# A change to a kernel

A Trainium2 kernel in raw Bass. Each change is traced through the code before it is run; then its result is given, and at the end why.

## The inputs

From the reference program:

~~~python
D_MODEL = 1024
BATCH = 1
SEQ = 256
DEPTH = 2
D_A = 512
CONV_WIDTH = 3
H_B = 4
DK_B = 128
DV_B = 128
D_BK = H_B * DK_B
D_BV = H_B * DV_B
HGRN_CHUNK = 16
G_C = 4
GC_CH = 128
D_C = G_C * GC_CH
SGU_CHUNK = 128
D_FF = 2816
N_EXPERTS = 8
TOP_K = 2
D_FF_EXPERT = 2816
N_DENSE = (DEPTH + 1) // 2
N_MOE = DEPTH // 2
N_IN = 3 * D_A + 2 * D_BK + 2 * D_BV + 2 * D_C + 3 * D_MODEL
EPS = 1e-6
LB_FLOOR = 1e-30
kernel_name = "hybrid_conv_hgrn2_gmlp_moe_adaln"
_drawn_inputs = setup_inputs
def setup_inputs(seed: int = 0) -> dict:
    key = jax.random.key(seed)
    ks = jax.random.split(key, 32)
    f32 = jnp.float32
    def nrm(k, shape, scale):
        return jax.random.normal(k, shape, f32) * scale
    return {
        "x": nrm(ks[0], (BATCH, SEQ, D_MODEL), 1.0),
        "c": nrm(ks[1], (BATCH, D_MODEL), 1.0),
        "ada_w": nrm(ks[2], (DEPTH, D_MODEL, 6 * D_MODEL), D_MODEL ** -0.5),
        "ada_b": nrm(ks[3], (DEPTH, 6 * D_MODEL), 0.02),
        "norm_mix_w": 1.0 + nrm(ks[4], (DEPTH, D_MODEL), 0.02),
        "norm_ffn_w": 1.0 + nrm(ks[5], (DEPTH, D_MODEL), 0.02),
        "w_in": nrm(ks[6], (DEPTH, D_MODEL, N_IN), D_MODEL ** -0.5),
        "conv_w": nrm(ks[7], (DEPTH, CONV_WIDTH, D_A), CONV_WIDTH ** -0.5),
        "hgrn_lb_logits": nrm(ks[8], (DEPTH, D_BK), 0.5),
        "hgrn_norm_w": 1.0 + nrm(ks[9], (DEPTH, D_BV), 0.02),
        "sgu_norm_w": 1.0 + nrm(ks[10], (DEPTH, D_C), 0.02),
        "sgu_w": nrm(ks[11], (DEPTH, G_C, SGU_CHUNK, SGU_CHUNK), SGU_CHUNK ** -0.5),
        "sgu_b": 1.0 + nrm(ks[12], (DEPTH, G_C, SGU_CHUNK), 0.1),
        "w_br_a": nrm(ks[13], (DEPTH, D_A, D_MODEL), D_A ** -0.5),
        "w_br_b": nrm(ks[14], (DEPTH, D_BV, D_MODEL), D_BV ** -0.5),
        "w_br_c": nrm(ks[15], (DEPTH, D_C, D_MODEL), D_C ** -0.5),
        "w_o": nrm(ks[16], (DEPTH, D_MODEL, D_MODEL), D_MODEL ** -0.5),
        "ffn_w1": nrm(ks[17], (N_DENSE, D_MODEL, D_FF), D_MODEL ** -0.5),
        "ffn_w3": nrm(ks[18], (N_DENSE, D_MODEL, D_FF), D_MODEL ** -0.5),
        "ffn_w2": nrm(ks[19], (N_DENSE, D_FF, D_MODEL), D_FF ** -0.5),
        "moe_router_w": nrm(ks[20], (N_MOE, D_MODEL, N_EXPERTS), D_MODEL ** -0.5),
        "moe_router_b": nrm(ks[21], (N_MOE, N_EXPERTS), 0.01),
        "moe_w1": nrm(ks[22], (N_MOE, N_EXPERTS, D_MODEL, D_FF_EXPERT), D_MODEL ** -0.5),
        "moe_w3": nrm(ks[23], (N_MOE, N_EXPERTS, D_MODEL, D_FF_EXPERT), D_MODEL ** -0.5),
        "moe_w2": nrm(ks[24], (N_MOE, N_EXPERTS, D_FF_EXPERT, D_MODEL), D_FF_EXPERT ** -0.5),
        "final_norm_w": 1.0 + nrm(ks[25], (D_MODEL,), 0.02),
    }
def setup_inputs(seed=0):
    import zlib
    import numpy as np
    out = dict(_drawn_inputs(seed))
    spreads = {}
    factors = {'hgrn_lb_logits': 3.821,
     'hgrn_norm_w': 14.009,
     'sgu_norm_w': 17.71,
     'moe_router_b': 33.455,
     'final_norm_w': 7.944,
     'norm_ffn_w': 3.29}
    for name, (base, spread) in spreads.items():
        noise = np.random.default_rng([zlib.crc32(name.encode()), seed]).standard_normal(out[name].shape)
        drawn = base * np.exp(spread * noise) if base else spread * noise
        out[name] = __import__('jax').numpy.asarray(drawn.astype(out[name].dtype))
    for name, factor in factors.items():
        out[name] = (out[name] * factor).astype(out[name].dtype)
    return out
~~~

## The kernel

This version passes the check below. Parts that the changes do not touch are left out, as marked.

~~~python
from contextlib import ExitStack
import concourse.bass as bass
from concourse import mybir
P = 128
F32 = mybir.dt.float32
F32R = mybir.dt.float32r
I32 = mybir.dt.int32
U32 = mybir.dt.uint32
U8 = mybir.dt.uint8
ALU = mybir.AluOpType
ACT = mybir.ActivationFunctionType
AX_X = mybir.AxisListType.X
T = 256
TT = T // P
D = 1024
KD = D // P
HB = 4
FF = 2816
NF = FF // P
NE = 8
DEPTH = 2
EPS = 1e-6
LB_FLOOR = 1e-30
NLEV = 9
CAP = 104
# ... lines 26 to 31 stand in the diff
HEAD_GROUPS = ["f", "q", "ab", "ac", "ah", "i", "v", "u", "g"]
BRANCHES = ["a", "c", "b"]
ADA_B, C_ROW, LB_ROW, NA_ROWS = 0, 96, 104, 112
NMIX, NFFN, CONV, HNW, SNW, NB_ROWS = 0, 16, 32, 56, 64, 72
PIECE = 1024
GROUPS = [list(range(4 * g, min(4 * g + 4, NF))) for g in range(-(-NF // 4))]
HID_PIECES = [8 if len(g) == 4 else 4 for g in GROUPS]
HID = sum(HID_PIECES)
NPC = HID + NF
RAW = 11
SPL = 6
AHEAD = SPL - 1
# ... lines 44 to 52 left out
assert sum(FFN_TAKE) == KD * len(FFN_ADA)
FFN_SUMS = {next(p for p in range(NF // 2) if sum(FFN_TAKE[:p + 1]) >= KD * (n + 1)) + 1: s
            for n, s in enumerate(FFN_ADA)}
# ... lines 56 to 61 stand in the diff
def unit_plan():
    plan = [(("x", j), "A") for j in range(4)] + [(("vec", 0), "A")]
    for l in range(DEPTH):
# ... lines 65 to 68 left out
        for b in BRANCHES:
            plan += [((l, "gate" + b, j), "A") for j in range(4)]
            plan += [((l, "y" + b, j), "D") for j in range(4)]
        plan += [((l, "wo", j), "D") for j in range(4)]
        if l == 0:
# ... lines 74 to 80 stand in the diff
    for l in range(DEPTH):
        plan += [((l, "norm1"), "A")]
        if l == 0:
            plan += [(("ada", 1), "D"), (("ada", 0), "D")]
# ... lines 85 to 94 left out
UNITS = unit_plan()
EVENTS = event_plan()
UNIT_AT = {k: n for n, (k, _) in enumerate(UNITS)}
EVENT_AT = {k: n for n, (k, _) in enumerate(EVENTS)}
def unit_signals():
    used = direct = 0
    signal = {}
    for key, _ in UNITS:
        kind = key[1] if len(key) == 3 and isinstance(key, tuple) else key[0]
        if kind in ("i", "v", "ffn"):
            used += 4 if key[-1] % 2 == 0 else 0
            signal[key] = ("used", used, used)
        elif kind in HEAD_GROUPS or kind in ("gatea", "gateb", "gatec", "wo", "ya", "yb", "yc"):
            used += 1 if kind[0] == "y" else 2
            signal[key] = ("used", used, used)
        else:
            direct += 1
# ... lines 112 to 118 stand in the diff
    def section():
        s = next(sections)
        return [(("ada", k), "ada_w", s // 6, k * P, (s % 6) * D, PIECE) for k in range(KD)]
    for k, (zero, one) in enumerate(zip(section(), section())):
        use = ("mod", k // 2) if k % 2 else ("ada1", k)
        out += [zero, (use,) + one[1:]]
    for l in range(DEPTH):
# ... lines 126 to 135 left out
        for b in BRANCHES:
            gates = [("split", "w_in", l, q * 512, GATE0[b] + 256 * j, 256) for j in range(4) for q in range(2)]
# ... lines 138 to 176 left out
def emptied(plan, upto, who):
    return sum(1 for _, w in plan[:upto + 1] if w == who)
def program(nc, x, c, ada_w, ada_b, norm_mix_w, norm_ffn_w, w_in, conv_w, lb_logits, hgrn_norm_w,
# ... lines 180 to 182 left out
    with ExitStack() as ctx:
        def sb(name, shape, dt=F32):
            return ctx.enter_context(nc.sbuf_tensor(name, shape, dt))
        def sem(name):
            return ctx.enter_context(nc.semaphore(name))
        psU = [ctx.enter_context(nc.psum_tensor(f"psU{i}", [P, 512], F32)) for i in range(4)]
        psA = [ctx.enter_context(nc.psum_tensor(f"psA{i}", [P, 512], F32)) for i in range(4)]
        T_BANKS = [psA[2 * (EVENT_AT["gather0"] % 2) + j] for j in range(2)]
        Y_BANKS = [psA[2 * ((EVENT_AT["gather0"] + 1) % 2) + j] for j in range(2)]
# ... lines 192 to 194 left out
        with ExitStack() as dense:
            hS = dense.enter_context(nc.sbuf_tensor("hS", [P, 2, KD, T], F32R))
            merged = dense.enter_context(nc.sbuf_tensor("merged", [P, KD, T], F32))
# ... lines 198 to 203 left out
        work = sb("work", [P, 10, 1024])
# ... lines 205 to 213 left out
        ident = sb("ident", [P, P])
        ones = sb("ones", [P, P])
        tri = sb("tri", [P, P])
        rstd = sb("rstd", [P, T])
        vst = sb("vst", [P, 8])
        early = sb("early", [P, 4])
        eps = sb("eps", [P, 1])
        small = sb("small", [P, 16])
        iotas = sb("iotas", [P, 2, P], I32)
        rtw = sb("rtw", [P, KD, NE])
        rtb = sb("rtb", [P, NE])
# ... lines 225 to 233 stand in the diff
        FB, KB, QB, GB, QT, KT, ITOK, AB, AC, AH = (work[:, j, :] for j in range(10))
        VTOK, UB, GS, YB, OSQ, OSD = AB, AC, KB, FB, KT, QT
        hidden0 = work[:, 0:6, :].rearrange("p a b -> p (a b)")[:, 0:NF * T].rearrange("p (f t) -> p f t", t=T)
        xrow = sig[:, :, :].rearrange("p a b -> p (a b)").rearrange("p (t d) -> p t d", t=TT)
        stackA = merged[:, 0, 0:P]
        stackB = merged[:, 1, 0:P]
        wrow = AC.rearrange("p (l g s) -> p l g s", l=DEPTH, g=HB)
        htok = work[:, 0:2, :]
# ... lines 242 to 253 stand in the diff
        s_fw = sem("finalw_loaded")
        s_out = sem("out_stored")
# ... lines 256 to 262 left out
        s_unit = sem("unit_ready")
        s_uA = sem("act_unit_emptied")
        s_uD = sem("dve_unit_emptied")
        s_ev = sem("event_ready")
        s_eA = sem("act_event_emptied")
# ... lines 268 to 276 left out
        s_v = sem("dve_step")
# ... lines 278 to 284 left out
        s_yl = sem("branch_input_low")
        s_mh = sem("merged_high")
# ... lines 287 to 313 stand in the diff
            (stackA[ADA_B:ADA_B + 96, :], ada_b.rearrange("l (r p) -> (l r) p", p=P)),
            (stackA[C_ROW:C_ROW + KD, :], c.rearrange("b (r p) -> (b r) p", p=P)),
# ... lines 316 to 330 left out
        def _(sp):
# ... lines 332 to 351 left out
            for pos, (_, name, l, row, col, cols) in enumerate(PIECES):
# ... lines 353 to 355 left out
                src = tensors[name][l, row:row + k * P, col:col + cols].rearrange("(k p) n -> p k n", p=P)
                sp.dma_start(raw[:, pos % RAW, :].rearrange("p (k n) -> p k n", k=k), src) \
                    .then_inc(s_raw[pos % RAW], 16)
            def item_sources(e):
                w1, w3 = (w[0, bass.ds(e, 1)].rearrange("a d f -> (a d) f") for w in (moe_w1, moe_w3))
                w2 = moe_w2[0, bass.ds(e, 1)].rearrange("a f d -> (a f) d")
                src = []
# ... lines 363 to 368 left out
            def load_piece(n, k, src):
                slot = (RAW0 + n) % RAW
                sp.dma_start(raw[:, slot, :].rearrange("p (k n) -> p k n", k=k), src).then_inc(s_raw[slot], 16)
            def first_pieces(i, e):
                for n, (k, src) in enumerate(item_sources(e)[:RAW]):
                    sp.lower_ap(src)
                    who, count = low_part(NPC - RAW + n)
                    sp.wait_ge(s_lo[who], (i - 1) * LOWS[who] + (LOW0[who] + count))
                    load_piece(n, k, src)
            def other_pieces(i, e):
                for n, (k, src) in list(enumerate(item_sources(e)))[RAW:]:
                    sp.lower_ap(src)
                    who, count = low_part(n - RAW)
                    sp.wait_ge(s_lo[who], i * LOWS[who] + (LOW0[who] + count))
                    load_piece(n, k, src)
# ... lines 384 to 389 stand in the diff
            other_pieces(NE - 1, NE - 1)
            sp.wait_ge(s_items, 1)
            n_items = sp.value_load(nitem[0:1, 0:1], min_val=NE, max_val=MAXI)
# ... lines 393 to 397 left out
            for tt in range(TT):
                sp.wait_ge(s_fin, tt + 1)
                sp.dma_start(out[0, tt * P:(tt + 1) * P, :], oacc[:, tt, :]).then_inc(s_out, 16)
            sp.wait_ge(s_out, 16 * TT)
        @block.gpsimd
        def _(pool):
            step = 0
            def link(ins):
                nonlocal step
                step += 1
                ins.then_inc(s_pool, 1)
                pool.wait_ge(s_pool, step)
# ... lines 410 to 427 left out
            def low(n):
                pool.wait_ge(s_hi, n + 1)
                pool.tensor_tensor(split[:, n % SPL, 1, :], raw[:, SPLIT_POS[n] % RAW, :],
                                   split[:, n % SPL, 0, :].bitcast(F32), ALU.subtract).then_inc(s_lo["G"], 1)
            for n in range(NSPLIT):
                if n == (NSPLIT + 2 * NF) // 2:
                    pool.wait_ge(s_ev, EVENT_AT[(0, "o")] + 1)
                    pool.memset(sc[:, :, :, :], 0.0).then_inc(s_sc, 1)
                if LOW[n][0] == "G":
                    low(n)
            pool.wait_ge(s_unit, SIGNAL["mod", 10][1])
# ... lines 439 to 445 stand in the diff
            def open_unit(key):
                n = units[0]
                assert UNITS[n][0] == key, (key, UNITS[n])
                if n >= 4:
                    who = UNITS[n - 4][1]
                    pe.wait_ge(s_uA if who == "A" else s_uD, emptied(UNITS, n - 4, who))
                units[0] += 1
                return psU[n % 4]
            def open_event(key):
                n = events[0]
                assert EVENTS[n][0] == key, (key, EVENTS[n])
                if n >= 2:
                    who = EVENTS[n - 2][1]
                    pe.wait_ge(s_eA if who == "A" else s_eD, emptied(EVENTS, n - 2, who))
                events[0] += 1
                return psA[2 * (n % 2)], psA[2 * (n % 2) + 1]
            def mm(o, a, b, start, stop):
                return pe.matmul(o, a, b, start=start, stop=stop, skip_group_check=True)
# ... lines 464 to 493 left out
            def project_rows(key):
                banks = [open_unit(key(tt)) for tt in range(TT)]
# ... lines 496 to 634 left out
            def dense_ffn():
                for pair in range(NF // 2):
                    banks = [open_unit(("ffn", 2 * pair + m)) for m in range(2)]
# ... lines 638 to 650 left out
                for key in ("down0", "down1"):
                    banks = open_event(key)
# ... lines 653 to 691 left out
            for j in range(4):
# ... lines 693 to 697 left out
                last.then_inc(s_unit, 1)
            pe.wait_ge(s_small, 16 * len(stacks))
            bank = open_unit(("vec", 0))
            pe.transpose(bank[:, 0:NA_ROWS], stackA[0:NA_ROWS, :], ident[0:NA_ROWS, 0:NA_ROWS])
            pe.transpose(bank[:, NA_ROWS:NA_ROWS + NB_ROWS], stackB[0:NB_ROWS, :],
                         ident[0:NB_ROWS, 0:NB_ROWS]).then_inc(s_unit, 1)
# ... lines 704 to 714 stand in the diff
                    if tt == 0:
                        pe.wait_ge(s_hh, 3 * KD // 2 + k // 2 + 1)
                    last = mm(bank[:, tt * NE:(tt + 1) * NE], merged[:, k, tt * P:(tt + 1) * P], rtw[:, k, :],
                              k == 0, k == KD - 1)
            last.then_inc(s_unit, 1)
# ... lines 720 to 725 left out
            mm(bank[:, 2 * NE:3 * NE], ones[:, :], route[:, 0, NE:2 * NE], False, True).then_inc(s_unit, 1)
            for key, src in (("htok", merged), ("xtok", xT)):
                for j in range(4):
                    bank = open_unit((key, j))
                    tt, half = j // 2, j % 2
# ... lines 731 to 733 left out
                    last.then_inc(s_unit, 1)
            pe.wait_ge(s_gw, 1)
            for j in range(2):
# ... lines 737 to 739 left out
                last.then_inc(s_unit, 1)
            def gather(banks):
                for m in range(KD):
                    for tt in range(TT):
# ... lines 744 to 760 stand in the diff
            pe.wait_ge(s_items, 1)
            n_items = pe.value_load(nitem[0:1, 0:1], min_val=NE, max_val=MAXI)
            with pe.Fori(0, n_items) as i:
                def piece(n, stationary, outs):
# ... lines 765 to 770 left out
                    last.then_inc(s_used, 1)
                def turn(g):
                    pe.wait_ge(s_hrow, i * len(GROUPS) + (g + 1))
                    if g >= 2:
                        pe.wait_ge(s_hlo, i * len(GROUPS) + (g - 1))
                    for m in range(len(GROUPS[g])):
                        last = pe.transpose(T_BANKS[g % 2][:, m * CAP:(m + 1) * CAP],
                                            sig[0:CAP, 2 + g % 2, m * P:(m + 1) * P], ident[0:CAP, 0:CAP])
                    last.then_inc(s_turn, 1)
                n = 0
                for g, tiles in enumerate(GROUPS):
# ... lines 782 to 790 stand in the diff
                        per = PIECE // width
                        for q in range(KD // per):
                            piece(n, lambda xs, k: xE[:, xs, k, :],
                                  [(o, q * per + kk, slice(kk * width, (kk + 1) * width),
                                    q == 0 and kk == 0, q == KD // per - 1 and kk == per - 1) for kk in range(per)])
                            n += 1
# ... lines 797 to 823 stand in the diff
        def _(act):
            step = [0]
            def link(ins):
                step[0] += 1
                ins.then_inc(s_a, 1)
                act.wait_ge(s_a, step[0])
            split_now = [0]
            def high_parts(upto):
                for n in range(split_now[0], min(upto, NSPLIT)):
                    pos = SPLIT_POS[n]
                    act.wait_ge(s_raw[pos % RAW], 16 * (pos // RAW + 1))
                    if n >= SPL:
                        act.wait_ge(s_used, n - SPL + 1)
                    copy(split[:, n % SPL, 0, :], raw[:, pos % RAW, :]).then_inc(s_hi, 1)
                split_now[0] = max(split_now[0], min(upto, NSPLIT))
            def unit(key):
                kind, count, used = SIGNAL[key]
                upto = used + AHEAD
                if "gate" in str(key):
                    upto = min(upto, SIGNAL[key[0], key[1], 3][2] + 4)
                elif key[0] == "ffn":
                    upto = min(used + 4, SIGNAL["ffn", NF - 1][2])
                if used:
                    high_parts(upto)
                act.wait_ge(s_used if kind == "used" else s_unit, count)
                return psU[UNIT_AT[key] % 4]
# ... lines 850 to 853 left out
            def copy(o, i):
                return act.activation(o, i, ACT.Copy)
# ... lines 856 to 866 left out
            def norm(l, second):
# ... lines 868 to 884 left out
                for k in range(KD):
# ... lines 886 to 889 left out
                    ins = act.activation(dst, merged[:, k, :], ACT.Identity, bias=mod[:, l, sh:sh + 1])
                    if k % 2:
                        ins.then_inc(s_hh, 1)
            def half(buf, j):
                return buf[:, j * 512:(j + 1) * 512]
            def mixer(l):
# ... lines 896 to 899 left out
                for g in HEAD_GROUPS:
                    for j in range(2):
# ... lines 902 to 916 left out
                        if (g, j) == ("g", 0):
                            banks = event((l, "ostat"))
                            std(half(OSD, 0), banks[0][:, :], P)
                            std(half(OSD, 1), banks[1][:, :], P).then_inc(s_eA, 1)
                        if (g, j) == ("u", 0):
                            banks = event((l, "o"))
                            act.activation(half(OSQ, 0), banks[0][:, :], ACT.Square)
                            act.activation(half(OSQ, 1), banks[1][:, :], ACT.Square).then_inc(s_osq, 1)
                for n, b in enumerate(BRANCHES):
                    for j in range(4):
# ... lines 927 to 934 left out
                        if j == 0:
                            act.wait_ge(s_y, 3 * l + {"a": 1, "c": 2, "b": 3}[b])
                            src = {"a": AH, "c": UB, "b": YB}[b]
# ... lines 938 to 945 left out
            for f in range(NF):
                bank = unit(("ffn", f))
                act.activation(sig[:, f % 4, 0:T], bank[:, 0:T], ACT.Sigmoid).then_inc(s_sig, 1)
            mixer(1)
            def item_high(i, n):
                pos = RAW0 + n
                act.wait_ge(s_raw[pos % RAW], i * (16 * NPC // RAW) + 16 * (pos // RAW + 1))
                act.wait_ge(s_used, i * NPC + (USED0 + n - SPL + 1))
                copy(split[:, (NSPLIT + n) % SPL, 0, :], raw[:, pos % RAW, :]).then_inc(s_hi, 1)
# ... lines 955 to 962 stand in the diff
            for j in range(2):
                copy(g2bc[:, j * 512:(j + 1) * 512], unit(("g2", j))[:, :]).then_inc(s_uA, 1)
            def tokens(banks):
                for j in range(2):
                    last = copy(xE[:, 0, 4 * j:4 * j + 4, :].rearrange("p a b -> p (a b)"), banks[j][:, 0:4 * CAP])
                last.then_inc(s_xhi, 1)
            tokens(event("gather0"))
# ... lines 970 to 980 stand in the diff
                    copy(hidE[:, 0, tiles[0]:tiles[-1] + 1, :].rearrange("p a b -> p (a b)"),
                         T_BANKS[g % 2][:, 0:len(tiles) * CAP]).then_inc(s_hhi, 1)
                for n in range(NPC):
                    if n >= first:
# ... lines 985 to 992 stand in the diff
                        tokens(psU[0:2])
# ... lines 994 to 1001 stand in the diff
                std(vst[:, 2 + tt:3 + tt], vst[:, tt:tt + 1], D).then_inc(s_vst, 1)
        @block.vector
        def _(dve):
            step = [0]
            def link(ins):
                step[0] += 1
                ins.then_inc(s_v, 1)
            def settle():
                dve.wait_ge(s_v, step[0])
# ... lines 1011 to 1018 left out
            def unit(key):
                kind, count, used = SIGNAL[key]
                upto = used + AHEAD - 1
                if key[0] in ("ffn", "mod"):
                    upto = min(upto, SIGNAL["ffn", NF - 1][2])
                if used:
                    low_parts(upto)
                dve.wait_ge(s_used if kind == "used" else s_unit, count)
                return psU[UNIT_AT[key] % 4]
            def unit_done(key):
                dve.wait_ge(s_uD, emptied(UNITS, UNIT_AT[key], "D"))
            def event(key):
                n = EVENT_AT[key]
                dve.wait_ge(s_ev, n + 1)
                return psA[2 * (n % 2)], psA[2 * (n % 2) + 1]
            TTN, TS, STT = dve.tensor_tensor, dve.tensor_scalar, dve.scalar_tensor_tensor
# ... lines 1035 to 1041 stand in the diff
            link(TTN(xor, iotas[:, 0, :], iotas[:, 1, :], ALU.bitwise_xor))
            link(TTN(above, iotas[:, 1, :], iotas[:, 0, :], ALU.is_gt))
            settle()
# ... lines 1045 to 1053 left out
            TTN(lbs[:, 1, 1, :], vecs[:, LB_ROW + HB:LB_ROW + 2 * HB], vecs[:, LB_ROW:LB_ROW + HB],
                ALU.subtract).then_inc(s_lbsig, 1)
# ... lines 1056 to 1326 left out
            for f in range(NF):
# ... lines 1328 to 1332 left out
                if f % 2:
                    pair = f // 2
# ... lines 1335 to 1345 left out
            for e in range(2):
                for m in range(4):
                    if m == 0:
                        dve.wait_ge(s_dn, e + 1)
                        banks = [psA[2 * (EVENT_AT[f"down{e}"] % 2) + b] for b in range(2)]
# ... lines 1351 to 1353 left out
                    ins = STT(xT[:, ch, :], banks[m // 2][:, (m % 2) * T:(m % 2 + 1) * T],
# ... lines 1355 to 1371 left out
            for ch in range(KD):
                ins = TS(g2col[:, ch * P:(ch + 1) * P], ones[:, :], mod[:, 1, 40 + ch:41 + ch], None, ALU.mult)
# ... lines 1374 to 1376 left out
            iota8 = small[:, 8:16]
            def pair(row):
                return route[:, row, :].rearrange("p (t e) -> p t e", t=TT)
            SEL, LG, ONE, TWO, GATE, POS, IDX, TMP, CNT = 0, 1, 2, 3, 4, 5, 6, 7, 11
# ... lines 1381 to 1387 left out
            TTN(cur[:, 0:2], mx8[:, :, 0], mx8[:, :, 1], ALU.subtract).then_inc(s_prob, 1)
# ... lines 1389 to 1393 left out
            for tt in range(TT):
                for row, k in ((ONE, 0), (TWO, 1)):
                    link(TS(route[:, row, tt * NE:(tt + 1) * NE], iota8,
# ... lines 1397 to 1444 stand in the diff
            while shift < NO:
                dst = 4 if src == 3 else 3
                settle()
                link(dve.tensor_copy(ov[:, dst, 0:shift], ov[:, src, 0:shift]))
                link(TTN(ov[:, dst, shift:NO], ov[:, src, shift:NO], ov[:, src, 0:NO - shift], ALU.add))
                src, shift = dst, 2 * shift
            settle()
# ... lines 1452 to 1469 stand in the diff
                    last = TTN(x_lo, banks[j][:, 0:4 * CAP], x_hi.bitcast(F32), ALU.subtract)
                last.then_inc(s_xlo, 1)
            def expert_rows():
                for part in range(2):
                    o = slice(part * 512, (part + 1) * 512)
                    last = TTN(ye[0:CAP, o], Y_BANKS[part][0:CAP, :], g2bc[0:CAP, o], ALU.mult)
                last.then_inc(s_ye, 1)
# ... lines 1477 to 1503 stand in the diff
                    dve.wait_ge(s_hhi, i * len(GROUPS) + (g + 1))
# ... lines 1505 to 1558 stand in the diff
        "sgu_norm_w", "sgu_w", "sgu_b", "w_br_a", "w_br_b", "w_br_c", "w_o", "ffn_w1", "ffn_w3", "ffn_w2",
        "moe_router_w", "moe_router_b", "moe_w1", "moe_w3", "moe_w2", "final_norm_w"]
# ... lines 1561 to 1575 left out
~~~

## The check

Each version is built for the chip and then run in the instruction-level simulator with its race detector on. The run must end, and the outputs must be finite and agree with the reference within bounds. A version can fail by a data race, a semaphore race, a deadlock, NaN or inf, wrong values, a read of memory that it has not written, or a refusal by the build. The simulator fills memory that was never written with NaN and refuses most reads of bytes that still belong to an earlier tile.

## Change 1, to the kernel above

~~~diff
--- before.py
+++ after.py
@@ -26,6 +26,7 @@
 JEX = -(-T // CAP) - 1
 REX = (2 * T) // (CAP + 1)
 MAXI = NE + REX
+ROWS = (MAXI + 1) * CAP
 COLS = {n: 512 * c for c, n in enumerate(["ab", "ac", "ah", "q", "f", "i", "g", "u", "v"])}
 GATE0 = {"a": 4608, "b": 5632, "c": 6656}
 NO_LEVEL = [("f", 0), ("f", 1), ("q", 0), ("q", 1), ("i", 1)]
@@ -56,6 +57,7 @@
 G_END = [sum(HID_PIECES[:g + 1]) for g in range(len(GROUPS))]
 G_W1 = [G_END[g] - HID_PIECES[g] // 2 for g in range(len(GROUPS))]
 GATHER_AT = HID + 8
+LAST_TURN = 2
 def low_part(n):
     return "V", n + 1
 LOWS = {"V": NPC, "G": 0}
@@ -74,7 +76,7 @@
             plan += [(("ffn", j), "D") for j in range(NF)] + [(("mod", s), "D") for s in DOWN_ADA]
     plan += [("logits", "D"), ("rank", "D")]
     plan += [(("htok", j), "A") for j in range(4)] + [(("xtok", j), "A") for j in range(4)]
-    plan += [(("g2", j), "A") for j in range(2)] + [("sel0", "gates")]
+    plan += [(("g2", j), "A") for j in range(2)]
     return plan
 def event_plan():
     plan = []
@@ -112,7 +114,7 @@
             signal[key] = ("direct", direct, used)
     return signal, used
 SIGNAL, NSPLIT = unit_signals()
-USED0 = NSPLIT + 1
+USED0 = NSPLIT
 def dense_pieces():
     sections = iter(ADA_ORDER)
     out = []
@@ -225,9 +227,15 @@
         route = sb("route", [P, 12, 2 * NE])
         cur = sb("cur", [P, 8])
         slots = sb("slots", [P, CAP])
-        items = sb("items", [P, MAXI + 1, 2])
+        items = sb("items", [P, MAXI + 1])
         itemi = sb("itemi", [P, MAXI + 1], I32)
         nitem = sb("nitem", [P, 1], I32)
+        prob = sb("prob", [P, 4])
+        rows = sb("rows", [P, 2, 4])
+        rowi = sb("rowi", [P, 2, 4], U32)
+        chunk = sb("chunk", [P, JEX + 1, NE])
+        lastrow = sb("lastrow", [P, 2])
+        stored = sb("stored", [P, 1])
         mx8 = sb("mx8", [P, 2, 8])
         ix8 = sb("ix8", [P, 2, 8], U32)
         ov = sb("ov", [P, 8, NE * JEX])
@@ -242,12 +250,16 @@
         oacc = work[:, 4:6, :]
         ye = work[:, 6, :]
         scf = sc[:, :, :, :].rearrange("p a b c -> p (a b c)")
-        gwT = scf[:, 0:2 * T].rearrange("p (a t) -> p a t", t=T)
+        gwT = scf[:, 0:T]
         sel = scf[:, 2 * T:2 * T + 4 * CAP].rearrange("p (a t s) -> p a t s", a=2, t=TT)
         ada1 = work[:, 9, :]
         g2bc = work[:, 7, :]
         g2col = work[:, 8, :]
         fwbc = adacc[:, :]
+        xrow1 = work[:, 9, :]
+        yg = work[:, 0:4, :]
+        xrows = nc.dram_tensor("token_rows", (ROWS, D), F32, kind="Internal").ap()
+        yrows = nc.dram_tensor("expert_rows", (ROWS, D), F32, kind="Internal").ap()
         s_small = sem("small_loaded")
         s_x = sem("x_loaded")
         s_more = sem("later_small_loaded")
@@ -287,27 +299,36 @@
         s_ml = sem("merged_low")
         s_mg = sem("merged_ready")
         s_sel = sem("selection_ready")
-        s_gw = sem("gate_rows_ready")
+        s_gw = sem("g2_columns_ready")
+        s_fr = sem("final_reciprocal")
         s_items = sem("items_ready")
         s_prob = sem("top2_prob_ready")
-        s_zero = sem("expert_buffers_zeroed")
+        s_zero = sem("zero_rows_ready")
+        s_fill = sem("dram_rows_zeroed")
+        s_idx = sem("row_indices_ready")
+        s_xst = sem("token_rows_scattered")
+        s_xld = sem("expert_tokens_loaded")
+        s_yst = sem("expert_rows_stored")
+        s_allst = sem("other_items_rows_stored")
+        s_ygl = sem("expert_rows_gathered")
+        s_lastg = sem("last_gates_ready")
         s_rt = sem("routing_ready")
         s_fin = sem("final_rows_ready")
         s_raw = [sem(f"piece{i}_loaded") for i in range(RAW)]
         s_hi = sem("act_high_parts")
         s_lo = {"V": sem("dve_low_parts"), "G": sem("pool_low_parts")}
         s_used = sem("pieces_used")
-        s_silu = sem("hidden_sigmoid_rows")
+        s_silu = sem("hidden_silu_rows")
         s_hrow = sem("hidden_rows_ready")
         s_turn = sem("hidden_rows_turned")
         s_hhi = sem("hidden_high_ready")
         s_hlo = sem("hidden_low_ready")
-        s_gath = sem("tokens_gathered")
+        s_gath = sem("next_tokens_turned")
         s_xhi = sem("tokens_high_ready")
         s_xlo = sem("tokens_low_ready")
         s_sct = sem("scatter_results")
         s_add = sem("scatter_added")
-        s_gate = sem("gate_columns_ready")
+        s_gate = sem("last_gates_turned")
         s_ye = sem("expert_rows_ready")
         block = ctx.enter_context(nc.Block())
         stacks = [
@@ -384,6 +405,11 @@
             for n, (k, src) in enumerate(item_sources(0)[:RAW]):
                 released(RAW0 - RAW + n)
                 load_piece(n, k, src)
+            sp.wait_ge(s_zero, 1)
+            for dram in (xrows, yrows):
+                sp.dma_start(dram.rearrange("(a p) d -> p a d", p=CAP),
+                             ye[0:CAP, :].rearrange("p (a d) -> p a d", a=1).to_broadcast([CAP, MAXI + 1, D])) \
+                    .then_inc(s_fill, 16)
             with sp.Fori(0, NE - 1) as e:
                 other_pieces(e, e)
                 first_pieces(e + 1, e + 1)
@@ -439,7 +465,33 @@
             pool.dma_start(fwbc, final_norm_w.rearrange("(a d) -> a d", a=1).to_broadcast([P, D])).then_inc(s_fw, 16)
             pool.wait_ge(s_uD, emptied(UNITS, UNIT_AT[(1, "wo", 3)], "D"))
             pool.memset(ye, 0.0).then_inc(s_zero, 1)
-            pool.memset(gwT[:, 0, :], 0.0).then_inc(s_zero, 1)
+            pool.wait_ge(s_fill, 32)
+            pool.dma_start(yrows[ROWS - 1:ROWS, :], ye[0:1, :]).then_inc(s_yst, 16)
+            pool.wait_ge(s_idx, 1)
+            pool.wait_ge(s_uA, emptied(UNITS, UNIT_AT[("htok", 3)], "A"))
+            for k in range(2):
+                for tt in range(TT):
+                    pool.indirect_dma_start(xrows, bass.IndirectOffsetOnAxis(rowi[:, 0, 2 * k + tt:2 * k + tt + 1], 0),
+                                            htok[:, tt, :], None).then_inc(s_xst, 16)
+            pool.wait_ge(s_xst, 64)
+            pool.dma_start(xrow1[0:CAP, :], xrows[CAP:2 * CAP, :]).then_inc(s_xld, 16)
+            pool.wait_ge(s_items, 1)
+            n_items = pool.value_load(nitem[0:1, 0:1], min_val=NE, max_val=MAXI)
+            with pool.Fori(0, n_items - 1) as i:
+                pool.wait_ge(s_gath, i + 1)
+                pool.dma_start(xrow1[0:CAP, :], xrows.rearrange("(a p) d -> a p d", p=CAP)[bass.ds(i + 2, 1)]
+                               .rearrange("a p d -> (a p) d")).then_inc(s_xld, 16)
+                pool.wait_ge(s_ye, i + 2)
+                pool.dma_start(yrows.rearrange("(a p) d -> a p d", p=CAP)[bass.ds(i, 1)]
+                               .rearrange("a p d -> (a p) d"), ye[0:CAP, :]).then_inc(s_yst, 16)
+            pool.wait_ge(s_yst, n_items * 16)
+            pool.tensor_tensor(stored[:, :], ones[:, 0:1], ones[:, 0:1], ALU.add).then_inc(s_allst, 1)
+            pool.wait_ge(s_allst, 1)
+            for k in range(2):
+                for tt in range(TT):
+                    pool.indirect_dma_start(yg[:, 2 * k + tt, :], None, yrows,
+                                            bass.IndirectOffsetOnAxis(rowi[:, 1, 2 * k + tt:2 * k + tt + 1], 0)) \
+                        .then_inc(s_ygl, 16)
         @block.tensor
         def _(pe):
             units, events, pieces, direct = [0], [0], [0], [0]
@@ -704,11 +756,6 @@
             mixer(0)
             dense_ffn()
             mixer(1)
-            pe.wait_ge(s_zero, 2)
-            pe.wait_ge(s_eA, emptied(EVENTS, EVENT_AT[(1, "norm2")], "A"))
-            for half in range(2):
-                last = mm(Y_BANKS[half][0:CAP, :], gwT[:, 0, 0:CAP], ye[:, half * 512:(half + 1) * 512], True, True)
-            last.then_inc(s_used, 1)
             bank = open_unit("logits")
             for tt in range(TT):
                 for k in range(KD):
@@ -744,17 +791,21 @@
                         last = mm(banks[m // 4][:, (m % 4) * CAP:(m % 4 + 1) * CAP], htok[:, tt, m * P:(m + 1) * P],
                                   sel[:, 0, tt, :], tt == 0, tt == 1)
                 return last
+            def turn_tokens(banks):
+                for m in range(KD):
+                    last = pe.transpose(banks[m // 4][:, (m % 4) * CAP:(m % 4 + 1) * CAP],
+                                        xrow1[0:CAP, m * P:(m + 1) * P], ident[0:CAP, 0:CAP])
+                return last
             def turn_gates(bank):
                 for tt in range(TT):
                     last = pe.transpose(bank[0:CAP, tt * P:(tt + 1) * P], sel[:, 1, tt, :], ident[:, :])
                 return last
             def scatter(j):
                 tt, half = j // 2, j % 2
-                mm(psU[j][:, :], gwT[0:CAP, 0, tt * P:(tt + 1) * P], ye[0:CAP, half * 512:(half + 1) * 512],
+                mm(psU[j][:, :], gwT[0:CAP, tt * P:(tt + 1) * P], ye[0:CAP, half * 512:(half + 1) * 512],
                    True, True).then_inc(s_sct, 1)
             pe.wait_ge(s_sel, 1)
             pe.wait_ge(s_uA, emptied(UNITS, UNIT_AT[("htok", 3)], "A"))
-            turn_gates(open_unit("sel0")).then_inc(s_unit, 1)
             gather(open_event("gather0")).then_inc(s_ev, 1)
             assert (units[0], events[0], pieces[0], direct[0]) == (len(UNITS), len(EVENTS), NSPLIT, len(DIRECT_POS))
             pe.wait_ge(s_uA, emptied(UNITS, len(UNITS), "A"))
@@ -782,9 +833,7 @@
                     width = len(tiles) * P
                     if g == 0:
                         pe.wait_ge(s_xlo, i + 1)
-                    elif g == 1:
-                        pe.wait_ge(s_gate, i + 1)
-                    else:
+                    elif g > 1:
                         pe.wait_ge(s_hrow, i * len(GROUPS) + (g - 1))
                     for which in range(2):
                         o = psU[2 * (g % 2) + which][0:CAP, 0:width]
@@ -797,27 +846,23 @@
                     if g:
                         turn(g - 1)
                 pe.wait_ge(s_ye, i + 1)
-                for j in range(2):
-                    scatter(j)
-                turn(len(GROUPS) - 1)
-                for j in range(2, 4):
-                    scatter(j)
-                pe.wait_ge(s_sel, i + 2)
-                pe.wait_ge(s_add, i * 4 + 1)
-                turn_gates(psU[0]).then_inc(s_sct, 1)
                 for f in range(NF):
+                    if f == LAST_TURN:
+                        turn(len(GROUPS) - 1)
                     if n == GATHER_AT:
-                        pe.wait_ge(s_gate, i + 2)
-                        gather(psU[0:2]).then_inc(s_gath, 1)
+                        pe.wait_ge(s_xld, (i + 1) * 16)
+                        turn_tokens(psU[0:2]).then_inc(s_gath, 1)
                     if f % 4 == 0:
                         pe.wait_ge(s_hlo, i * len(GROUPS) + (f // 4 + 1))
                     piece(n, lambda xs, k: hidE[:, xs, k, :],
                           [(Y_BANKS[half][0:CAP, :], f, slice(half * 512, (half + 1) * 512), f == 0, f == NF - 1)
                            for half in range(2)])
                     n += 1
+            pe.wait_ge(s_xlo, n_items + 1)
+            pe.wait_ge(s_lastg, 2)
+            turn_gates(psU[0]).then_inc(s_gate, 1)
+            pe.wait_ge(s_gate, 2)
             pe.wait_ge(s_ye, n_items + 1)
-            pe.wait_ge(s_gate, n_items + 1)
-            pe.wait_ge(s_xlo, n_items + 1)
             for j in range(4):
                 scatter(j)
         @block.scalar
@@ -955,8 +1000,8 @@
             for n in range(SPL):
                 item_high(0, n)
             act.wait_ge(s_prob, 1)
-            act.activation(cur[:, 2:4], cur[:, 0:2], ACT.Sigmoid)
-            act.activation(cur[:, 4:6], cur[:, 0:2], ACT.Sigmoid, scale=-1.0).then_inc(s_prob, 1)
+            act.activation(prob[:, 0:2], cur[:, 0:2], ACT.Sigmoid)
+            act.activation(prob[:, 2:4], cur[:, 0:2], ACT.Sigmoid, scale=-1.0).then_inc(s_prob, 1)
             for key, dst in (("htok", htok), ("xtok", oacc)):
                 for j in range(4):
                     copy(dst[:, j // 2, (j % 2) * 512:(j % 2 + 1) * 512], unit((key, j))[:, :]).then_inc(s_uA, 1)
@@ -970,11 +1015,11 @@
             act.wait_ge(s_items, 1)
             n_items = act.value_load(nitem[0:1, 0:1], min_val=NE, max_val=MAXI)
             def item(i, first):
-                def sigmoid_rows(g):
+                def silu_rows(g):
                     width = len(GROUPS[g]) * P
                     act.wait_ge(s_used, i * NPC + (USED0 + G_W1[g]))
                     act.activation(sig[0:CAP, g % 2, 0:width], psU[2 * (g % 2)][0:CAP, 0:width],
-                                   ACT.Sigmoid).then_inc(s_silu, 1)
+                                   ACT.Silu).then_inc(s_silu, 1)
                 def tiles_high(g):
                     tiles = GROUPS[g]
                     act.wait_ge(s_turn, i * len(GROUPS) + (g + 1))
@@ -985,8 +1030,8 @@
                         item_high(i, n)
                     for g in range(len(GROUPS)):
                         if n == G_W1[g] - 1 + AHEAD:
-                            sigmoid_rows(g)
-                        if n == (G_END[g + 1] - 1 + AHEAD if g < len(GROUPS) - 1 else HID + AHEAD):
+                            silu_rows(g)
+                        if n == (G_END[g + 1] - 1 + AHEAD if g < len(GROUPS) - 1 else HID + LAST_TURN - 1 + AHEAD):
                             tiles_high(g)
                     if n == GATHER_AT - 1 + AHEAD:
                         act.wait_ge(s_gath, i + 1)
@@ -994,8 +1039,10 @@
             item(0, SPL)
             with act.Fori(1, n_items) as i:
                 item(i, 0)
+            act.wait_ge(s_gate, 1)
+            copy(gwT[0:CAP, :], psU[0][0:CAP, 0:T]).then_inc(s_gate, 1)
             for tt in range(TT):
-                act.wait_ge(s_add, n_items * 4 + (2 * tt + 2))
+                act.wait_ge(s_add, 2 * tt + 2)
                 act.activation(work[:, 8 + tt, :], oacc[:, tt, :], ACT.Square, accum_out=vst[:, tt:tt + 1]).then_inc(s_a, 1)
                 step[0] += 1
                 act.wait_ge(s_a, step[0])
@@ -1035,7 +1082,7 @@
             BV = NA_ROWS
             link(dve.memset(eps[:, :], EPS))
             link(dve.memset(work[:, 4:6, :], 0.0))
-            link(dve.memset(items[:, :, :], 0.0))
+            link(dve.memset(items[:, :], 0.0))
             dve.wait_ge(s_const, 9)
             xor = work[:, 0, 0:P].bitcast(I32)
             above = work[:, 1, 0:P]
@@ -1397,48 +1444,20 @@
                             route[:, IDX, tt * NE + k:tt * NE + k + 1], None, ALU.is_equal))
             settle()
             TTN(route[:, SEL, :], route[:, ONE, :], route[:, TWO, :], ALU.add).then_inc(s_rt, 1)
-            dve.wait_ge(s_prob, 2)
-            for tt in range(TT):
-                o = slice(tt * NE, (tt + 1) * NE)
-                link(TS(route[:, TMP, o], route[:, ONE, o], cur[:, 2 + tt:3 + tt], None, ALU.mult))
-            settle()
-            for tt in range(TT):
-                o = slice(tt * NE, (tt + 1) * NE)
-                link(STT(route[:, GATE, o], route[:, TWO, o], cur[:, 4 + tt:5 + tt], route[:, TMP, o],
-                         ALU.mult, ALU.add))
             dve.wait_ge(s_rt, 1)
             bank = unit("rank")
             link(TTN(route[:, POS, :], bank[:, 0:2 * NE], route[:, SEL, :], ALU.mult))
             dve.tensor_copy(route[:, CNT, 0:NE], bank[:, 2 * NE:3 * NE]).then_inc(s_uD, 1)
-            both = route[:, GATE:POS + 1, :].rearrange("p r (t e) -> p (r t) e", t=TT)
-            picked = route[:, TMP:TMP + 3, :].rearrange("p r e -> p (r e)")[:, 0:4 * NE] \
-                .rearrange("p (r e) -> p r e", e=NE)
-            hot = route[:, 10, 0:NE]
-            def select(row, last, link, settle):
-                if last is not None:
-                    dve.wait_ge(s_sel, last)
-                link(dve.tensor_copy(cur[:, 6:8], row))
-                settle()
-                link(TS(hot, iota8, cur[:, 6:7], None, ALU.is_equal))
-                settle()
-                link(TTN(picked, both, route[:, 10:11, 0:NE].to_broadcast([P, 4, NE]), ALU.mult))
-                settle()
-                link(dve.reduce_sum(cur[:, 0:4], picked, AX_X))
-                settle()
-                link(TS(cur[:, 4:6], cur[:, 2:4], cur[:, 7:8], None, ALU.subtract))
-                settle()
-                for tt in range(TT):
-                    link(TS(sel[:, 0, tt, :], slots[:, :], cur[:, 4 + tt:5 + tt], None, ALU.is_equal))
-                    ins = TS(sel[:, 1, tt, :], slots[:, :], cur[:, 4 + tt:5 + tt], cur[:, tt:tt + 1],
-                             ALU.is_equal, ALU.mult)
-                    if tt == 0:
-                        link(ins)
-                ins.then_inc(s_sel, 1)
-            select(items[:, 0, :], None, link, settle)
+            settle()
+            for tt in range(TT):
+                ins = TS(sel[:, 0, tt, :], slots[:, :], route[:, POS, tt * NE:tt * NE + 1], None, ALU.is_equal)
+                if tt == 0:
+                    link(ins)
+            ins.then_inc(s_sel, 1)
             unit_done("rank")
             NO = NE * JEX
-            link(dve.memset(items[:, MAXI, 0:1], -1.0))
-            link(dve.tensor_copy(items[:, 0:NE, 0], iota8))
+            link(dve.memset(items[:, MAXI:MAXI + 1], -1.0))
+            link(dve.tensor_copy(items[:, 0:NE], iota8))
             for j in range(JEX):
                 link(TS(ov[:, 2, j * NE:(j + 1) * NE], route[:, CNT, 0:NE], float(CAP * (j + 1)), None, ALU.is_gt))
             src, shift = 2, 1
@@ -1452,18 +1471,61 @@
             for r in range(REX):
                 link(STT(ov[:, 5, :], ov[:, src, :], float(r + 1), ov[:, 2, :], ALU.is_equal, ALU.mult))
                 settle()
-                for col in range(2):
-                    link(TTN(ov[:, 6 + col, :], ov[:, 5, :], ov[:, col, :], ALU.mult))
-                settle()
-                for col in range(2):
-                    link(dve.reduce_sum(items[:, NE + r, col:col + 1], ov[:, 6 + col, :], AX_X))
+                link(TTN(ov[:, 6, :], ov[:, 5, :], ov[:, 0, :], ALU.mult))
+                settle()
+                link(dve.reduce_sum(items[:, NE + r:NE + r + 1], ov[:, 6, :], AX_X))
             settle()
-            link(TS(items[:, NE:MAXI, 0], items[:, NE:MAXI, 0], -1.0, None, ALU.add))
+            link(TS(items[:, NE:MAXI], items[:, NE:MAXI], -1.0, None, ALU.add))
             link(TS(nitem[:, :], ov[:, src, NO - 1:NO], float(NE), None, ALU.add))
             settle()
-            dve.tensor_copy(itemi[:, :], items[:, :, 0]).then_inc(s_items, 1)
-            bank = unit("sel0")
-            dve.tensor_copy(gwT[0:CAP, 1, :], bank[0:CAP, 0:T]).then_inc(s_gate, 1)
+            dve.tensor_copy(itemi[:, :], items[:, :]).then_inc(s_items, 1)
+            def row_numbers():
+                link(TS(chunk[:, 0, :], iota8, float(CAP), -1.0, ALU.mult, ALU.add))
+                for j in range(1, JEX + 1):
+                    link(TS(chunk[:, j, :], ov[:, src, (j - 1) * NE:j * NE], float(CAP), float(CAP * (NE - 1 - j) - 1),
+                            ALU.mult, ALU.add))
+                settle()
+                for j in range(JEX, 0, -1):
+                    link(TTN(chunk[:, j, :], chunk[:, j, :], chunk[:, j - 1, :], ALU.subtract))
+                    settle()
+                base = [chunk[:, j:j + 1, :].to_broadcast([P, TT, NE]) for j in range(JEX + 1)]
+                link(TTN(pair(GATE), pair(POS), base[0], ALU.add))
+                settle()
+                for j in range(1, JEX + 1):
+                    link(TS(route[:, TMP, :], route[:, POS, :], float(CAP * j), None, ALU.is_gt))
+                    settle()
+                    link(TTN(pair(TMP), pair(TMP), base[j], ALU.mult))
+                    settle()
+                    link(TTN(route[:, GATE, :], route[:, GATE, :], route[:, TMP, :], ALU.add))
+                    settle()
+                link(TTN(route[:, TMP:TMP + 2, :], route[:, ONE:TWO + 1, :],
+                         route[:, GATE:GATE + 1, :].to_broadcast([P, 2, 2 * NE]), ALU.mult))
+                settle()
+                link(dve.reduce_sum(rows[:, 0, :], route[:, TMP:TMP + 2, :].rearrange("p k (t e) -> p (k t) e", t=TT),
+                                    AX_X))
+                settle()
+                dve.tensor_copy(rowi[:, 0, :], rows[:, 0, :]).then_inc(s_idx, 1)
+            def early_rows():
+                for c in range(2):
+                    link(TS(lastrow[:, c:c + 1], ov[:, src, NO - 1:NO], float(CAP), float(CAP * (NE - 1) - c),
+                            ALU.mult, ALU.add))
+                settle()
+                link(TS(route[:, TMP, 0:4], rows[:, 0, :], lastrow[:, 0:1], None, ALU.is_lt))
+                link(TS(rows[:, 1, :], rows[:, 0, :], -float(ROWS - 1), None, ALU.add))
+                settle()
+                link(TTN(rows[:, 1, :], rows[:, 1, :], route[:, TMP, 0:4], ALU.mult))
+                settle()
+                link(TS(rowi[:, 1, :], rows[:, 1, :], float(ROWS - 1), None, ALU.add))
+                link(TS(route[:, TMP, 4:8], rows[:, 0, :], lastrow[:, 1:2], None, ALU.subtract))
+                dve.wait_ge(s_prob, 2)
+                settle()
+            def last_gates(tt):
+                for k in range(2):
+                    c = 2 * k + tt
+                    link(TS(sel[:, 1, tt, :] if k == 0 else sel[:, 0, tt, :], slots[:, :], route[:, TMP, 4 + c:5 + c],
+                            prob[:, c:c + 1], ALU.is_equal, ALU.mult))
+                settle()
+                TTN(sel[:, 1, tt, :], sel[:, 1, tt, :], sel[:, 0, tt, :], ALU.add).then_inc(s_lastg, 1)
             def tokens_low(banks):
                 for j in range(2):
                     x_hi, x_lo = (xE[:, part, 4 * j:4 * j + 4, :].rearrange("p a b -> p (a b)") for part in range(2))
@@ -1477,27 +1539,15 @@
             dve.wait_ge(s_uA, emptied(UNITS, len(UNITS), "A"))
             dve.wait_ge(s_xhi, 1)
             tokens_low(event("gather0"))
-            dve.wait_ge(s_zero, 2)
             dve.wait_ge(s_items, 1)
             n_items = dve.value_load(nitem[0:1, 0:1], min_val=NE, max_val=MAXI)
-            before = step[0]
-            STEPS = len(GROUPS) + 9
             def item(i, first):
-                n_link = [0]
-                def ilink(ins):
-                    n_link[0] += 1
-                    ins.then_inc(s_v, 1)
-                def isettle():
-                    dve.wait_ge(s_v, i * STEPS + (before + n_link[0]))
                 def hidden_rows(g):
                     width = len(GROUPS[g]) * P
-                    one = psU[2 * (g % 2)][0:CAP, 0:width]
                     three = psU[2 * (g % 2) + 1][0:CAP, 0:width]
                     dve.wait_ge(s_silu, i * len(GROUPS) + (g + 1))
                     s = sig[0:CAP, g % 2, 0:width]
-                    ilink(TTN(s, s, one, ALU.mult))
                     dve.wait_ge(s_used, i * NPC + (USED0 + G_END[g]))
-                    isettle()
                     TTN(sig[0:CAP, 2 + g % 2, 0:width], s, three, ALU.mult).then_inc(s_hrow, 1)
                 def tiles_low(g):
                     tiles = GROUPS[g]
@@ -1505,54 +1555,53 @@
                     h_hi, h_lo = (hidE[:, part, tiles[0]:tiles[-1] + 1, :].rearrange("p a b -> p (a b)")
                                   for part in range(2))
                     TTN(h_lo, T_BANKS[g % 2][:, 0:len(tiles) * CAP], h_hi.bitcast(F32), ALU.subtract).then_inc(s_hlo, 1)
-                def add_rows(j):
-                    dve.wait_ge(s_sct, i * 5 + (j + 1))
-                    o = oacc[:, j // 2, (j % 2) * 512:(j % 2 + 1) * 512]
-                    TTN(o, o, psU[j][:, :], ALU.add).then_inc(s_add, 1)
                 LAST = len(GROUPS) - 1
                 for n in range(NPC):
                     if n >= first:
                         item_low(i, n)
-                    if n == AHEAD - 1:
+                    if first and n == G_END[0]:
+                        row_numbers()
+                    if first and n == G_END[1]:
+                        early_rows()
+                    if first and n in (G_END[2], G_END[3]):
+                        last_gates(int(n == G_END[3]))
+                    if first and n == AHEAD - 1:
+                        dve.wait_ge(s_fill, 32)
+                        dve.wait_ge(s_yst, 16)
+                        dve.memset(ye[0:CAP, 0:1], 0.0).then_inc(s_ye, 1)
+                    if not first and n == AHEAD - 1:
                         dve.wait_ge(s_used, i * NPC + USED0)
+                        dve.wait_ge(s_yst, i * 16)
                         expert_rows()
                     for g in range(len(GROUPS)):
                         if n == G_END[g] + 3:
                             hidden_rows(g)
-                        if n == (G_END[g + 1] if g < LAST else HID + 1) + 3:
+                        if n == (G_END[g + 1] if g < LAST else HID + LAST_TURN) + 3:
                             tiles_low(g)
-                    if n == G_END[0] + 5:
-                        select(items[:, bass.ds(i + 1, 1), :].rearrange("p a b -> p (a b)"), i + 1, ilink, isettle)
-                    if n == HID + 3:
-                        for j in range(2):
-                            add_rows(j)
-                    if n == HID + 4:
-                        for j in range(2, 4):
-                            add_rows(j)
-                        dve.wait_ge(s_add, i * 4 + 4)
-                        ilink(dve.tensor_copy(gwT[0:CAP, 0, :], gwT[0:CAP, 1, :]))
-                        isettle()
-                        dve.wait_ge(s_sct, i * 5 + 5)
-                        dve.tensor_copy(gwT[0:CAP, 1, :], psU[0][0:CAP, 0:T]).then_inc(s_gate, 1)
                     if n == GATHER_AT + 4:
                         dve.wait_ge(s_xhi, i + 2)
                         tokens_low(psU[0:2])
-                assert n_link[0] == STEPS, n_link
             item(0, SPL - 2)
             with dve.Fori(1, n_items) as i:
                 item(i, 0)
-            dve.wait_ge(s_v, n_items * STEPS + before)
+            dve.wait_ge(s_ygl, 64)
+            for k in range(2):
+                for tt in range(TT):
+                    c = 2 * k + tt
+                    link(STT(oacc[:, tt, :], yg[:, c, :], prob[:, c:c + 1], oacc[:, tt, :], ALU.mult, ALU.add))
+                settle()
             dve.wait_ge(s_used, n_items * NPC + USED0)
+            dve.wait_ge(s_yst, n_items * 16)
             expert_rows()
             for j in range(4):
-                dve.wait_ge(s_sct, n_items * 5 + (j + 1))
+                dve.wait_ge(s_sct, j + 1)
                 o = oacc[:, j // 2, (j % 2) * 512:(j % 2 + 1) * 512]
                 TTN(o, o, psU[j][:, :], ALU.add).then_inc(s_add, 1)
             dve.wait_ge(s_fw, 16)
             for tt in range(TT):
                 dve.wait_ge(s_vst, 2 * TT + tt + 1)
-                dve.reciprocal(vst[:, 4 + tt:5 + tt], vst[:, 2 + tt:3 + tt]).then_inc(s_gw, 1)
-                dve.wait_ge(s_gw, 2 + tt)
+                dve.reciprocal(vst[:, 4 + tt:5 + tt], vst[:, 2 + tt:3 + tt]).then_inc(s_fr, 1)
+                dve.wait_ge(s_fr, 1 + tt)
                 STT(oacc[:, tt, :], oacc[:, tt, :], vst[:, 4 + tt:5 + tt], fwbc, ALU.mult,
                     ALU.mult).then_inc(s_fin, 1)
 _INS = ["x", "c", "ada_w", "ada_b", "norm_mix_w", "norm_ffn_w", "w_in", "conv_w", "hgrn_lb_logits", "hgrn_norm_w",
~~~

### Trace

1. Inventory, in diff order.
 - Constants: `ROWS`=(12+1)*104=1352, `LAST_TURN`=2, the `sel0` unit dropped, `USED0=NSPLIT`.
 - Buffers: `items` narrowed; `prob`, `rows`, `rowi`, `chunk`, `lastrow`, `stored` added; `gwT` one plane; `xrow1`=work[9], `yg`=work[0:4]; DRAM `xrows`, `yrows`.
 - Semaphores: `s_fill`, `s_idx`, `s_xst`, `s_xld`, `s_yst`, `s_allst`, `s_ygl`, `s_lastg`, `s_fr`; new meanings for `s_gate`, `s_gath`.
 - SP: two zero fills. Pool: zero row, four scatters, a load/store loop, four gathers.
 - PE: zero matmul removed, `turn_tokens`, late `turn(5)`, gates only at the end.
 - ACT: probabilities into `prob`, Silu, final `gwT` copy.
 - DVE: `select` removed; row numbers, last gates, weighted sum added; `s_zero` and `s_sct` waits changed.

2. Constants: JEX=2, REX=4, MAXI=12. GROUPS has 6 entries, G_END=8,16,24,32,40,44, NPC=66, GATHER_AT=52, AHEAD=5. The removed zero matmul carried one `s_used`, matching the drop of 1 in `USED0`. Piece n of item i ends at NSPLIT+66i+n+1, and `item_high` waits for the piece six earlier. The counts agree.

3. Are the row numbers right? `sel[:, 0]` compares `slots` with POS for expert 0; the old item 0 subtracted offset 0, and unselected POS is 0, so slots are one-based. For POS<=104 the row is 104e-1+POS. For extra chunk j the raw entry is 104*ov+104*(7-j)-1; adding POS gives 104*(7+ov)+(POS-104j)-1, and items place cumulative r+1 at 8+r=7+ov. The descending loop subtracts raw chunk1 from chunk2, then chunk0 from chunk1, so the additions telescope. Largest item 11 ends at row 1247. In bounds, and the rows are distinct.

4. Last item: `lastrow[0]`=104*(n_items-1), `lastrow[1]` one less. Earlier rows keep their number, later ones become 1351, the zero row. `TMP[4:8]`=row-start+1, matching one-based slots; earlier rows give <=0 and match nothing. `prob[:, c]` with c=2k+tt agrees with ACT's halves. Every assignment is counted once.

5. DVE same-engine reads. The Trainium skill's Vector engine page says the pipeline drain does not make a read-after-write safe. `row_numbers` has `settle()` after each dependent stage; `early_rows` settles before `rows[:,1]` is multiplied and before `last_gates`; `last_gates` settles before its sum. These run only with first=4, in item 0 outside the loop, so the Python step count is exact. `sel[:,0]` is overwritten at n=24 and n=32, after DVE waited for `gather0`. Closed.

6. Is `ye` overwritten while the fills read it? Pool memset gives `s_zero` 1; SP fills both tensors to `s_fill` 32; Pool writes the zero row to `s_yst` 16. DVE in item 0 at n=4 waits 32 and 16 before its one-column memset. SP waits only after its first eleven loads, on dense work that precedes items. Neither reuse nor a cycle arises.

7. Store count, n_items=8. `s_ye`: 1 in item 0, 2 in item 1, up to 8 in item 7, 9 at the end. Pool i=0 waits 2, stores chunk 0, `s_yst` 32. DVE item 1 waits 16; item 2 waits 32 before rewriting `ye`; item 7 waits 112; the end waits 128=16+7*16. Store i+1 cannot be issued before DVE has seen store i, so increments do not mix. PE's final wait 9 is met.

8. Load count. Chunk 1 gives `s_xld` 16; PE item 0 waits 16, then `s_gath` 1; Pool i=0 loads chunk 2 to 32. The last trip i=n_items-2 loads chunk n_items, at most 12 of 0..12, and gives 16*n_items, which the last item waits. Pool takes `s_gath` i+1 at piece 52 of item i, then `s_ye` i+2 early in item i+1, an order that cannot cycle. The DRAM read sees fills plus scatters after `s_xst` 64.

9. The four scatters are in flight together to `xrows`. The DMA page requires unique indices within one DMA; step 3 gives distinct rows across all four. Whether the detector works on resolved rows is not shown, which leaves some risk. `htok` is complete by the `s_uA` wait, `rowi` by `s_idx`. For the gathers, `rowi[:,1]` is settled before the later `s_ye` increments that Pool waits for, `s_allst` follows all stores, and `yg` overlays `htok`, whose readers PE and Pool are finished.

10. Removed waits: g==1 no longer waits `s_gate`. Banks psU[2:4] were last read by Silu(5) and `hidden_rows(5)`; PE's `turn(5)` at f==2 of the previous item waited `s_hrow` 6. For item 0, the final `s_uA` wait covers them. The removed norm2 `s_eA` wait guarded Y_BANKS; PE's logits wait on `s_hh`, which ACT raises after norm2, and on `s_ye` before down pieces. Still ordered.

11. Late turn. PE does pieces 44 and 45, then waits `s_hrow` 6. DVE at n=47 first does `tiles_low(4)`, needing ACT n=48 with `s_used` 43 and PE `turn(4)`; both precede piece 44. Then `hidden_rows(5)` needs Silu(5), issued at ACT n=46, and pieces up to 43. ACT n=50 needs 45 used and the turn; DVE n=49 follows `s_hhi`. T_BANKS[1] is free through `s_hlo` 4. Splits for 46..49 exist by then. No cycle. At 52, psU[0:2] were released by `s_hrow` 5; the next item's g=0 waits `s_xlo`.

12. End: PE waits `s_xlo` n_items+1 and `s_lastg` 2, turns gates into psU[0], ACT copies `gwT[0:CAP]` (`s_gate` 2), and scatters follow. `s_add` reaches 4, ACT waits 2 and 4. DVE's weighted sums settle for each k before reuse of `oacc`. The final Square writes work[8:10], whose PE readers finished. `s_fr` counts 1 and 2.

13. Legality: Silu is in the ScalarE page's list of functions; `TTN(s, three)` has one PSUM input; Pool touches only SBUF and DRAM. The sizes of the SBUF tensors grow by 188-52=136 bytes a partition; their total is not summed here.

14. Weighing: no certain fault appears. The riskiest new access is the reuse of `ye` beside its DRAM store, closed by `dve.wait_ge(s_yst, i * 16)`. Residual risk lies in the detector's view of the concurrent scatters and in register expressions in the build. The forecast is that it passes.

Verdict before the run: it passes the check (chance of passing: 77 in 100).

### Result

The version passed the check. It also gave the right result on a Trainium2 chip.

## Why change 1 passed

A near version failed with a data race:

~~~text
RaceCondition: Single-core race (core 0)
WRITE(work) without proper synchronization with prior op READ(work) that updates expert_rows_stored to 16, but this WRITE only waited on expert_rows_stored >= 0. The prior op is SDMA packets on HWDGE queue of SP (qSPDynamicHW) engines 0 (#335 on engine 0).
Prior Instruction I-711 :  SP DMACopy out=[dt.float32@expert_rows_set+1383424:[[1024, 1], [1, 1024]]] in=[dt.float32@work_set+6144:[[10240, 1], [1, 1024]]] queue=qSPDynamicHW mode=Copy oob_is_err=True cce_op=AluOpType.bypass single_packet=False ant_dge_precooked=True  update:S[expert_rows_stored]+=16
[cut]
~~~

From that version to this one:

~~~diff
--- before.py
+++ after.py
@@ -407,8 +407,8 @@
                 load_piece(n, k, src)
             sp.wait_ge(s_zero, 1)
-            sp.dma_start(xrows.rearrange("(a p) d -> p a d", p=CAP),
-                         ye[0:CAP, :].rearrange("p (a d) -> p a d", a=1).to_broadcast([CAP, MAXI + 1, D])) \
-                .then_inc(s_fill, 16)
-            sp.dma_start(yrows[ROWS - 1:ROWS, :], ye[0:1, :]).then_inc(s_yst, 16)
+            for dram in (xrows, yrows):
+                sp.dma_start(dram.rearrange("(a p) d -> p a d", p=CAP),
+                             ye[0:CAP, :].rearrange("p (a d) -> p a d", a=1).to_broadcast([CAP, MAXI + 1, D])) \
+                    .then_inc(s_fill, 16)
             with sp.Fori(0, NE - 1) as e:
                 other_pieces(e, e)
@@ -466,7 +466,8 @@
             pool.wait_ge(s_uD, emptied(UNITS, UNIT_AT[(1, "wo", 3)], "D"))
             pool.memset(ye, 0.0).then_inc(s_zero, 1)
+            pool.wait_ge(s_fill, 32)
+            pool.dma_start(yrows[ROWS - 1:ROWS, :], ye[0:1, :]).then_inc(s_yst, 16)
             pool.wait_ge(s_idx, 1)
             pool.wait_ge(s_uA, emptied(UNITS, UNIT_AT[("htok", 3)], "A"))
-            pool.wait_ge(s_fill, 16)
             for k in range(2):
                 for tt in range(TT):
@@ -1566,5 +1567,6 @@
                         last_gates(int(n == G_END[3]))
                     if first and n == AHEAD - 1:
-                        dve.wait_ge(s_fill, 16)
+                        dve.wait_ge(s_fill, 32)
+                        dve.wait_ge(s_yst, 16)
                         dve.memset(ye[0:CAP, 0:1], 0.0).then_inc(s_ye, 1)
                     if not first and n == AHEAD - 1:
~~~

The easiest break is plane 6 of `work`, `ye`. It is the zero source for three DMAs (the two fills and the `yrows[ROWS - 1:ROWS, :]` row), and DVE then starts writing it. At `n == AHEAD - 1` of item 0 DVE waits `s_fill` 32 and `dve.wait_ge(s_yst, 16)` before `dve.memset(ye[0:CAP, 0:1], 0.0)`. Later items wait `i * 16` and the end waits `n_items * 16`, so each rewrite follows the preceding store.

The near version waited only `s_fill` 16. Its message names I-711, an SP DMACopy: output offset 1383424 = 1351 * 1024, the last row of `yrows`; input offset 6144 = plane 6. The write to `work` had waited for `expert_rows_stored >= 0`. The message does not name the write; it is likely that memset. The hunk with `dve.wait_ge(s_yst, 16)` orders that pair.

Moving the row DMA to Pool behind `pool.wait_ge(s_fill, 32)` orders it after the new fill of the same DRAM row; a version with that move but without the DVE wait was not run.

The deciding rule comes from the message and agrees with the Trainium skill's DMA page: a wait for the DMA's full semaphore increment shows that it has finished, and the semaphore of a DMA issued before it does not.

The trace in hindsight. The forecast was right. Steps 6 and 7 decided it: step 6 requires both 32 on `s_fill` and 16 on `s_yst` before the memset, and step 7 carries the count to 128 for eight items, recounted as 16 + 7 * 16. Step 3 took the item table partly on trust, since the lines filling `ov[:, 0, :]` are left out. The pass settles for the checker the doubt about four scatters in flight to `xrows` and about the register expressions in waits; the separate chip run gave the right result.

To carry over. When a zeroed SBUF buffer feeds several DMAs that signal different semaphores, check that the first later write to it waits for the full count of every one of them, even a one-row copy.
